# A change to a kernel

A Trainium2 kernel in Tile. Each change is traced through the code before it is run; then its result is given, and at the end why.

## The reference

~~~python
import math
import jax, jax.numpy as jnp
from jax import lax
import numpy as np
D_MODEL = 2048
BATCH = 1
SEQ = 1024
DEPTH = 1
D_MIX = D_MODEL
SB_HEADS = 8
SB_HEAD_DIM = 128
SB_WIDTH = SB_HEADS * SB_HEAD_DIM
DF_HEADS = 8
DF_QK_DIM = 64
DF_V_DIM = 2 * DF_QK_DIM
DF_WIDTH = DF_HEADS * DF_V_DIM
ROPE_DIM = DF_QK_DIM // 4
ROPE_THETA = 500000.0
PLE_DIM = 256
Q_BLOCK = 128
NORM_EPS = 1e-6
SUBLN_EPS = 1e-5
LAMBDA_STD = 0.1
IN_SIZES = (SB_WIDTH, SB_WIDTH, SB_WIDTH, SB_WIDTH,
            DF_HEADS * 2 * DF_QK_DIM, DF_HEADS * 2 * DF_QK_DIM,
            DF_WIDTH, DF_WIDTH)
IN_COLS = sum(IN_SIZES)
kernel_name = "hybrid_stickbreak_diffattn_ple"
def rmsnorm(x, g, eps=NORM_EPS):
    xf = x.astype(jnp.float32)
    y = xf * lax.rsqrt(jnp.mean(xf * xf, axis=-1, keepdims=True) + eps)
    return (y * g.astype(jnp.float32)).astype(x.dtype)
def partial_rope(x, pos):
    half = ROPE_DIM // 2
    inv_freq = ROPE_THETA ** (-jnp.arange(0, ROPE_DIM, 2, dtype=jnp.float32) / ROPE_DIM)
    ang = pos.astype(jnp.float32)[:, None] * inv_freq[None, :]
    cos = jnp.cos(ang)[:, None, None, :].astype(x.dtype)
    sin = jnp.sin(ang)[:, None, None, :].astype(x.dtype)
    x1 = x[..., :half]
    x2 = x[..., half:ROPE_DIM]
    rot = jnp.concatenate([x1 * cos - x2 * sin, x2 * cos + x1 * sin], axis=-1)
    return jnp.concatenate([rot, x[..., ROPE_DIM:]], axis=-1)
def stick_breaking_attention(q, k, v):
    B, S, H, Dh = q.shape
    nb = S // Q_BLOCK
    scale = Dh ** -0.5
    kpos = jnp.arange(S)
    qb = q.reshape(B, nb, Q_BLOCK, H, Dh).transpose(1, 0, 2, 3, 4)
    def block(args):
        qi, bi = args
        z = jnp.einsum('bqhd,bkhd->bhqk', qi, k).astype(jnp.float32) * scale
        qpos = bi * Q_BLOCK + jnp.arange(Q_BLOCK)
        mask = kpos[None, :] < qpos[:, None]
        log_not_beta = jnp.where(mask, -jax.nn.softplus(z), 0.0)
        later = lax.cumsum(log_not_beta, axis=3, reverse=True) - log_not_beta
        w = jnp.where(mask, jnp.exp(jax.nn.log_sigmoid(z) + later), 0.0)
        return jnp.einsum('bhqk,bkhd->bqhd', w.astype(v.dtype), v)
    out = lax.map(block, (qb, jnp.arange(nb)))
    return out.transpose(1, 0, 2, 3, 4).reshape(B, S, H, Dh)
def differential_attention(q, k, v, lam):
    B, S, H, _, dq = q.shape
    nb = S // Q_BLOCK
    scale = dq ** -0.5
    kpos = jnp.arange(S)
    qb = q.reshape(B, nb, Q_BLOCK, H, 2, dq).transpose(1, 0, 2, 3, 4, 5)
    def block(args):
        qi, bi = args
        s = jnp.einsum('bqhcd,bkhcd->bhcqk', qi, k).astype(jnp.float32) * scale
        qpos = bi * Q_BLOCK + jnp.arange(Q_BLOCK)
        mask = kpos[None, :] <= qpos[:, None]
        pr = jax.nn.softmax(jnp.where(mask, s, -jnp.inf), axis=-1)
        a = pr[:, :, 0] - lam * pr[:, :, 1]
        return jnp.einsum('bhqk,bkhd->bqhd', a.astype(v.dtype), v)
    out = lax.map(block, (qb, jnp.arange(nb)))
    return out.transpose(1, 0, 2, 3, 4).reshape(B, S, H, v.shape[-1])
def setup_inputs(seed: int = 0) -> dict:
    key = jax.random.key(seed)
    ks = jax.random.split(key, 16)
    f32 = jnp.float32
    nrm = lambda k, shape, scale: jax.random.normal(k, shape, f32) * scale
    return {
        "x": nrm(ks[0], (BATCH, SEQ, D_MODEL), 1.0),
        "p": nrm(ks[1], (DEPTH, BATCH, SEQ, PLE_DIM), 1.0),
        "norm_mix_g": 1.0 + nrm(ks[2], (DEPTH, D_MODEL), 0.02),
        "w_in": nrm(ks[3], (DEPTH, D_MODEL, IN_COLS), D_MODEL ** -0.5),
        "lambda_q1": nrm(ks[4], (DEPTH, DF_QK_DIM), LAMBDA_STD),
        "lambda_k1": nrm(ks[5], (DEPTH, DF_QK_DIM), LAMBDA_STD),
        "lambda_q2": nrm(ks[6], (DEPTH, DF_QK_DIM), LAMBDA_STD),
        "lambda_k2": nrm(ks[7], (DEPTH, DF_QK_DIM), LAMBDA_STD),
        "subln_g": 1.0 + nrm(ks[8], (DEPTH, DF_V_DIM), 0.02),
        "w_out": nrm(ks[9], (DEPTH, D_MIX, D_MODEL), D_MIX ** -0.5),
        "norm_ple_g": 1.0 + nrm(ks[10], (DEPTH, D_MODEL), 0.02),
        "w_ple_gate": nrm(ks[11], (DEPTH, D_MODEL, D_MODEL), D_MODEL ** -0.5),
        "w_ple_proj": nrm(ks[12], (DEPTH, PLE_DIM, D_MODEL), PLE_DIM ** -0.5),
        "norm_final_g": 1.0 + nrm(ks[13], (D_MODEL,), 0.02),
    }
def reference(x, p, norm_mix_g, w_in, lambda_q1, lambda_k1, lambda_q2, lambda_k2, subln_g,
              w_out, norm_ple_g, w_ple_gate, w_ple_proj, norm_final_g):
    B, S, _ = x.shape
    pos = jnp.arange(S)
    split_at = [int(v) for v in np.cumsum(IN_SIZES)[:-1]]
    h = x
    for i in range(DEPTH):
        lambda_init = 0.8 - 0.6 * math.exp(-0.3 * i)
        hn = rmsnorm(h, norm_mix_g[i])
        proj = hn @ w_in[i]
        sb_q, sb_k, sb_v, sb_g, df_q, df_k, df_v, df_g = jnp.split(proj, split_at, axis=-1)
        sb_shape = (B, S, SB_HEADS, SB_HEAD_DIM)
        sb_out = stick_breaking_attention(sb_q.reshape(sb_shape), sb_k.reshape(sb_shape),
                                          sb_v.reshape(sb_shape)).reshape(B, S, SB_WIDTH)
        qk_shape = (B, S, DF_HEADS, 2, DF_QK_DIM)
        dq = partial_rope(df_q.reshape(qk_shape), pos)
        dk = partial_rope(df_k.reshape(qk_shape), pos)
        lam = (jnp.exp(jnp.sum(lambda_q1[i] * lambda_k1[i]).astype(jnp.float32))
               - jnp.exp(jnp.sum(lambda_q2[i] * lambda_k2[i]).astype(jnp.float32))
               + lambda_init)
        df_out = differential_attention(dq, dk, df_v.reshape(B, S, DF_HEADS, DF_V_DIM), lam)
        df_out = rmsnorm(df_out, subln_g[i], SUBLN_EPS) * (1.0 - lambda_init)
        df_out = df_out.reshape(B, S, DF_WIDTH)
        mixed = jnp.concatenate([sb_out * jax.nn.silu(sb_g), df_out * jax.nn.silu(df_g)], axis=-1)
        h = h + mixed @ w_out[i]
        gate = jax.nn.sigmoid(rmsnorm(h, norm_ple_g[i]) @ w_ple_gate[i])
        h = h + gate * (p[i] @ w_ple_proj[i])
    return rmsnorm(h, norm_final_g)
_drawn_inputs = setup_inputs
def setup_inputs(seed=0):
    import zlib
    import numpy as np
    out = dict(_drawn_inputs(seed))
    spreads = {}
    factors = {'norm_mix_g': 3.93,
     'lambda_k1': 6.312,
     'lambda_q2': 6.707,
     'subln_g': 69.371,
     'norm_ple_g': 200.0,
     'norm_final_g': 21.283,
     'p': 3.172,
     'w_ple_gate': 4.517,
     'w_ple_proj': 3.175}
    for name, (base, spread) in spreads.items():
        noise = np.random.default_rng([zlib.crc32(name.encode()), seed]).standard_normal(out[name].shape)
        drawn = base * np.exp(spread * noise) if base else spread * noise
        out[name] = __import__('jax').numpy.asarray(drawn.astype(out[name].dtype))
    for name, factor in factors.items():
        out[name] = (out[name] * factor).astype(out[name].dtype)
    return out
~~~

## The kernel

This version passes the check below. Parts that the changes do not touch are left out, as marked.

~~~python
import math
from collections import deque
from contextlib import ExitStack
from functools import partial
import numpy as np
import concourse.bass as bass
import concourse.tile as tile
from concourse import mybir
from concourse import bacc as _bacc
from concourse.bass_utils import run_bass_kernel_spmd
F32 = mybir.dt.float32
F32R = mybir.dt.float32r
BF16 = mybir.dt.bfloat16
U16 = mybir.dt.uint16
AF = mybir.ActivationFunctionType
ALU = mybir.AluOpType
AX = mybir.AxisListType
P = 128
D = 2048
S = 1024
HALF = 512
NK = D // P
H = 8
SB_SCALE = 128.0 ** -0.5
DF_SCALE = 64.0 ** -0.5
ORDER = [hd for j in range(8) for hd in (H + j, j)]
NVG = 2 * H
EARLY = ORDER[-2:]
KT = [2 * pc + k2 + 8 * kh for pc in range(4) for k2 in range(2) for kh in range(2)]
EPS = 1e-6
SUB_EPS = 1e-5
PRIO = 300
GVT = 1, 2, 3, 4, 5, 6, 7, 8, 14, 15, 16, 17
# ... lines 34 to 54 stand in the diff
LAM0 = 0.8 - 0.6 * math.exp(0.0)
NEG = -1.0e30
def build(nc, tc, ap):
    with ExitStack() as ctx:
        _body(ctx, nc, tc, ap)
def _body(ctx, nc, tc, ap):
    PSUM = bass.MemoryType.PSUM
    const = ctx.enter_context(tc.tile_pool(name="const", bufs=1))
    xp = ctx.enter_context(tc.tile_pool(name="xp", bufs=1))
    wp = ctx.enter_context(tc.tile_pool(name="wp", bufs=2))
    ev = ctx.enter_context(tc.tile_pool(name="ev", bufs=1))
    pp = ctx.enter_context(tc.tile_pool(name="pp", bufs=2, space=PSUM))
    dram = ctx.enter_context(tc.tile_pool(name="dram", bufs=1, space=bass.MemoryType.DRAM))
    V, G, A, T = nc.vector, nc.gpsimd, nc.scalar, nc.tensor
    gvec = const.tile([P, 3, NK], F32, name="gvec", tag="gvec")
    A.dma_start(gvec, ap["gvec"])
    ident = const.tile([P, P], F32, name="ident", tag="ident")
    masks = const.tile([P, P], BF16, name="masks", tag="masks")
    subg = const.tile([P, 1], F32, name="subg", tag="subg")
    lamv = ev.tile([P, 4, 64], F32, name="lamv", tag="sm", bufs=5)
    onesr = const.tile([P, P], F32R, name="onesr", tag="onesr")
    ones = onesr.bitcast(F32)
    G.memset(ones, 1.0 / P)
    eps6 = const.tile([P, 1], F32, name="eps6", tag="eps6")
    G.memset(eps6, EPS)
    eps5 = const.tile([P, 1], F32, name="eps5", tag="eps5")
    G.memset(eps5, SUB_EPS)
    lsum = const.tile([P, 2], F32, name="lsum", tag="lsum")
    lam = const.tile([P, 1], F32, name="lam", tag="lam")
    LOGS, SIGS = "natural_log_exp_and_others", "sigmoid_and_others"
    wide = []
    qzs = {}
    nqz = [0]
    def consts_late():
# ... lines 89 to 96 left out
        A.activation(out, ms, AF.Ln, bias=eps_t[:, 0:1], scale=scale)
        A.activation(out, out, AF.Exp, scale=-0.5)
# ... lines 99 to 107 left out
        def add(self, t, eng=G):
            if self.first:
                A.activation(self.acc, t, AF.Square)
                self.first = False
            else:
                s = ev.tile([P, HALF], F32, name="sq", tag=self.sq[0], bufs=self.sq[1])
                A.activation(s, t, AF.Square)
                lastadd[0] = eng.tensor_tensor(self.acc, self.acc, s, op=ALU.add)
# ... lines 116 to 129 left out
    def split_scaled(kt, src, gcol, place=None):
# ... lines 131 to 133 left out
        if gcol is None:
            lastx[0] = A.copy(h, src)
# ... lines 136 to 155 left out
    def wprep(wsrc, pc, half, hd, by_halves=False, raw=None, low=None):
# ... lines 157 to 160 left out
        stored = low is not None
        if not stored:
            low = wp.tile([P, 2, 2, 2, P], F32R, name="wlo", tag="wlo")
        lo = low
# ... lines 165 to 168 left out
        def split(o):
            side.later(1, lambda: A.copy(hi[:, o], raw[:, o]))
            if not stored:
                side.later(side.wlo, partial(lows, o))
# ... lines 173 to 177 left out
        return hi, lo if stored else [lo[:, 0], lo[:, 1]], partial(part, slice(1, 2))
    class Stream:
# ... lines 180 to 195 left out
        def prep(self, **kw):
            if self.raws:
                kw["raw"] = self.raws.popleft()
            if self.lows and self.lows[0][0] == len(self.todo):
                kw["low"] = self.lows.popleft()[1]
# ... lines 201 to 213 left out
    class Side:
# ... lines 215 to 219 left out
        def add(self, steps):
            self.q = sorted(self.q + [(self.now + t, fn) for t, fn in steps], key=lambda e: e[0])
# ... lines 222 to 225 left out
        def later(self, dt, fn):
            if self.written:
                self.add([(dt - 1, fn)])
            else:
                fn()
# ... lines 231 to 233 left out
    side = Side()
# ... lines 235 to 265 left out
    def mixed(half, hd, t):
# ... lines 267 to 278 left out
        if half == 1:
            side.later(TICK["neg"], negated)
# ... lines 281 to 288 left out
    def attention(at, pz, half, hd, q, qz, K, KL, VV, sg, vg, rcol):
        sb = hd < H
        seam = ("mid_" if half else "end_") if hd in ORDER[-2:] else ""
        def tk(nm):
            return TICK.get(seam + nm, TICK[nm])
# ... lines 294 to 304 left out
        def scores(c, rb):
            z = pz.tile([P, S], F32, name="z", tag="z")
            rs = slice(rb * P, rb * P + P)
            for ki, k in enumerate(K):
# ... lines 309 to 314 left out
                elif side_by_side:
                    T.matmul(o, q[:, c, rs], k[:, c, 3 * P:], start=True, stop=True)
                elif sb:
# ... lines 318 to 332 left out
            side.later(tk("sb_stick")[0], masked)
            return z
        def weights(rb, c):
# ... lines 336 to 338 left out
            if sb:
# ... lines 340 to 353 left out
                for dt, fn in zip(tk("sb_stick")[1:], (one, two, three)):
                    side.later(dt, fn)
                return
            def top():
                mx = at.tile([P, 1], F32, name="mx", tag="mx", bufs=8)
                add = wide[0][:, 0:nkey - off]
                if rb == 3:
                    V.tensor_tensor(wide[1][:, 0:P], z[:, 2 * P:3 * P], add[:, 0:P], op=ALU.add)
                    add = wide[1][:, 0:nkey - off]
                V.tensor_tensor_reduce(z[:, vw], z[:, vw], add, -DF_SCALE, 3.0e38, ALU.add, ALU.min, mx)
                side.later(tk("df_soft")[1], partial(one, mx))
            def one(mx):
                et = at.tile([P, S], F32, name="et", tag="pt") if c else row_block("et", rb)
                if c == 0:
                    es[rb, 2] = at.tile([P, 2], F32, name="l", tag="l", bufs=8)
                l = es[rb, 2]
                A.activation(et[:, vw], z[:, vw], AF.Exp, bias=mx[:, 0:1], scale=-1.0, accum_out=l[:, c:c + 1])
                es[rb, c] = et, l[:, c:c + 1]
            def inverse():
                l = es[rb, c][1]
                V.reciprocal(es[rb, 2], es[rb, 2])
                V.tensor_tensor(l, l, lam, op=ALU.mult)
            def two():
                et, l = es[rb, c]
                A.activation(et[:, vw], et[:, vw], AF.Copy, scale=l[:, 0:1])
            def three():
                et, l = es[rb, 1]
                e0, r0 = es[rb, 0]
                V.scalar_tensor_tensor(e0[:, vw], e0[:, vw], r0[:, 0:1], et[:, vw], op0=ALU.mult, op1=ALU.subtract)
                ws[rb] = e0
            side.later(tk("df_soft")[0], top)
            if c:
                side.later(tk("df_inv"), inverse)
                side.later(tk("df_soft")[2], two)
                side.later(tk("df_soft")[3], three)
        def values():
            v = at.tile([P, 2, 4, P], F32R, name="v", tag="v")
            whole = ev.tile([P, 4, P], F32, name="vw", tag="xt", bufs=4)
            words = whole.bitcast(U16).rearrange("p a (b c) -> p a b c", c=2)
# ... lines 393 to 404 stand in the diff
            tp = pp.tile([P, 2, 2 * P], F32, name="tp", tag="t")
            for j in range(2):
                for b in range(2):
                    if g0 + j < 2 * pr + b:
                        continue
                    T.transpose(tp[:, j, b * P:(b + 1) * P], ws[2 * pr + b][:, (g0 + j) * P:(g0 + j + 1) * P], ident)
            wh = at.tile([P, 2, 2 * P], F32R, name="awh", tag="awh")
            wl = at.tile([P, 2, 2 * P], F32R, name="awl", tag="awl")
            with tc.high_priority(offset=PRIO if sb else 0):
                parts(pr, g, tp, wh, wl)
        def parts(pr, g, tp, wh, wl):
            lead = None
            o = slice(0, 2)
            if g == 0:
                lead = at.tile([P, 2, P], F32R, name="lead", tag="lead")
                wjs[pr, g] = [lead, (wh[:, 1, :], wl[:, 1, :])]
                o = slice(1, 2)
            else:
                wjs[pr, g] = [(wh[:, j, :], wl[:, j, :]) for j in range(2)]
            def high():
                if g == 0:
                    A.copy(lead[:, 0], tp[:, 0, 0:P])
                A.copy(wh[:, o, :], tp[:, o, :])
            def low():
                if g == 0:
                    V.tensor_tensor(lead[:, 1], tp[:, 0, 0:P], lead[:, 0].bitcast(F32), op=ALU.subtract)
                V.tensor_tensor(wl[:, o, :], tp[:, o, :], wh[:, o, :].bitcast(F32), op=ALU.subtract)
            side.later(tk("parts")[0], high)
            side.later(tk("parts")[1], low)
        def mix(pr, g):
            if g == 0:
                avs[pr] = pp.tile([P, 4, P], F32, name="av", tag="t")
            av4 = avs[pr]
# ... lines 438 to 460 left out
            side.later(tk("sums")[0], lambda: A.copy(sm[:, 1, :], av4[:, 3, :]))
# ... lines 462 to 467 left out
            side.later(tk("sums")[1], summed)
            if sb or pr == 0:
                return
            def squared():
# ... lines 472 to 476 left out
                A.copy(sqh, sq)
                sqs[0] = both, sq, sqh
            def low():
# ... lines 480 to 483 left out
            side.later(tk("squared")[0], squared)
            side.later(tk("squared")[1], low)
        def norm():
# ... lines 487 to 499 left out
            side.later(TICK["norm"][0], roots)
            side.later(TICK["norm"][1], step)
# ... lines 502 to 504 left out
        def tick(k):
            return TICK[seam + k] if seam else TICK[k]
        gap = tick("gap")[half]
        if sb:
            t0 = tick("turn") + 2 * tick("lag") - 64
            ss, t1, tv = [[t0 - tick("lag") + t] for t in tick("sb_scores")], t0 + tick("sb_turn")[half] - 15, tick("sb_v")
        else:
            t0 = tick("turn") - 32
            ss = [[t0 + t for t in tick("df_scores")[2 * rb:2 * rb + 2]] for rb in range(4)]
            t1, tv = t0 + tick("df_turn")[half], t0 + tick("df_v")
        steps = [(t, partial(weights, rb, c)) for rb, ts in enumerate(ss) for c, t in enumerate(ts)]
        steps.append((tv, values))
        for pr, t, n in ((0, t0, n0), (1, t1, n1)):
            for g in range(n):
                if g:
                    steps.append((t + gap * g, partial(mix, pr, g - 1)))
                steps.append((t + gap * g, partial(turn, pr, g)))
            steps.append((t + gap * n, partial(mix, pr, n - 1)))
        if not sb:
            steps.append((t0 - 21.5, partial(A.preload_act_table_set, LOGS)))
            steps.append((t0 + 12, partial(A.preload_act_table_set, SIGS)))
            if half == 0 and hd == ORDER[-2]:
                steps.append((t0 + tick("df_norm") - 2.1, partial(A.preload_act_table_set, LOGS)))
            steps.append((t0 + tick("df_norm"), norm))
        return steps
    with tc.tile_pool(name="at", bufs=2) as at, tc.tile_pool(name="pz", bufs=2, space=PSUM) as pz:
# ... lines 531 to 547 left out
        class Seven:
            def __init__(self, w, n):
# ... lines 550 to 552 left out
                self.made, self.late, self.slot = [], 0, 0
# ... lines 554 to 556 left out
                self.extra, self.pause, self.ticks, self.chore = (), (), False, None
# ... lines 558 to 565 left out
            def split(self, nm, i, hi, lo, gain=None, raw=None, apart=False):
                raw = lo.bitcast(F32) if raw is None else raw
                if gain is None:
                    A.copy(hi, raw)
                else:
                    A.activation(hi, raw, AF.Copy, scale=gain)
                def low():
# ... lines 573 to 577 left out
                if apart:
                    self.soon.append((self.slot + 1, low))
                else:
                    low()
# ... lines 582 to 593 left out
            def load(self, u, parts=((0, slice(0, 4 * P)), (1, slice(0, 4 * P))), between=None):
# ... lines 595 to 605 left out
                def cast(k=slice(0, 2), f=slice(0, 4 * P)):
                    A.copy(hi[:, k, f], raw[:, k, f])
                    V.tensor_tensor(lo[:, k, f], raw[:, k, f], hi[:, k, f].bitcast(F32), op=ALU.subtract)
                return cast, fetch
            def begin(self):
# ... lines 611 to 614 left out
                for n, (ph, u) in enumerate(self.units):
                    for nm, fn in self.sources(n):
                        self.todo.append(((u, ph, nm), nm == "S4", fn, partial(self.wload, n + 2, 22) if nm == "S4" else None))
            def wload(self, n, *bs):
# ... lines 619 to 624 left out
                elif n < len(self.units):
# ... lines 626 to 655 left out
            def whigh(self):
# ... lines 657 to 668 left out
                else:
                    A.copy(t[:, 0], src)
# ... lines 671 to 686 left out
            def flush(self):
# ... lines 688 to 690 left out
                while self.soon:
                    self.slot += 1
                    self.due()
            def due(self):
                fns = [fn for n, fn in self.soon if n <= self.slot]
                self.soon = [e for e in self.soon if e[0] > self.slot]
                for fn in fns:
                    fn()
            def step(self):
                self.slot += 1
                if self.slot not in self.pause:
                    self.whigh()
                    self.wlow()
                if self.slot in self.extra:
# ... lines 705 to 707 left out
                if self.chore:
                    self.chore(self.slot)
                for _ in range(3 if len(self.xq) > 8 and not self.calm else 2):
                    e = next((e for e in self.xq if e[0] <= self.slot), None)
# ... lines 712 to 781 left out
        todo = deque([partial(split1, 1, i) for i in range(4)])
        todo.insert(2, partial(cast0, *parts[2]))
        todo.append(partial(cast1, *parts[2]))
        for i in range(4):
            todo.extend(combine(i))
            todo.extend(partial(divide, nm, i) for nm in (("S2", "S1", "S4") if i < 2 else ("S2", "S1")))
        todo.extend(partial(divide, "S3", i) for i in range(4))
# ... lines 789 to 793 left out
        for u in range(0, NVG, 2):
            aa = [pp.tile([P, HALF], F32, name="pa", tag="acc", bufs=2) for _ in range(2)]
            for i in range(2):
# ... lines 797 to 800 left out
                A.copy(s1, aa[i])
# ... lines 802 to 818 left out
            for i in range(2):
                gv.product(u + i, 0, "A12", aa[i], False)
                o = ftile()
                A.copy(o, aa[i])
# ... lines 823 to 867 left out
        def load_x(nm, i):
# ... lines 869 to 871 left out
            if src:
# ... lines 873 to 875 left out
                return partial(gv.split, nm, i, hi, lo, gcol(src[1]), raw, True)
            nc.sync.dma_start(lo.bitcast(F32), xcomb_d[("S1", "S2", "S3", "S4").index(nm), i])
            return partial(gv.split, nm, i, hi, lo, gcol(ka) if nm == "S3" else None, None, True)
# ... lines 879 to 887 left out
                    V.tensor_tensor(ssa[hf], ssa[hf], t, op=ALU.add)
            return fn
        X1 = {}
        def load_x1(i):
            kt = KT[8 + i]
            hi = xp.tile([P, HALF], F32R, name=f"xh{kt}", tag=f"xh{kt}")
            lo = xp.tile([P, HALF], F32R, name=f"xl{kt}", tag=f"xl{kt}")
            nc.sync.dma_start(lo.bitcast(F32), h_d[1, kt])
            def fn():
                A.activation(hi, lo.bitcast(F32), AF.Copy, scale=gcol(kt))
                gv.lastx = V.scalar_tensor_tensor(lo, lo.bitcast(F32), gcol(kt), hi.bitcast(F32), op0=ALU.mult, op1=ALU.subtract)
                X1[kt] = hi, lo
            return fn
        def after(u, ph, nm):
            if u < NVG - 1:
                return
            if ph == 0:
                gv.xq.extend((gv.slot + 2, load_x(nm, i)) for i in range(4))
            elif nm in ("S2", "S4"):
                gv.xq.extend((gv.slot + 2, load_x1(i + (4 if nm == "S4" else 0))) for i in range(4))
        gv.after = after
        gv.free = {12: stream.ahead, 21: stream.ahead}
        gv.extra, gv.pause = TICK["gvx"]
        chores = deque()
        for u in range(8):
            chores.extend((ap["w_out"][u, 0, k][:, 0], wout_d[u, k, 0], wout_d[u, k, 1]) for k in range(2))
        for hd in EARLY:
            for pc in range(4):
                chores.extend((ap["w_in"][hd][pc][:, o].rearrange("p a b c -> p (a b c)"), None, wlo_d[hd, pc][:, o].rearrange("p a b c -> p (a b c)")) for o in range(2))
        work, done = [], []
        rows = deque((kt, hf) for kt in range(NK) for hf in (1, 0))
        fetched = deque()
        def chore(slot):
# ... lines 921 to 941 stand in the diff
                V.tensor_tensor(lo, raw, hi.bitcast(F32), op=ALU.subtract)
                done.append(((hi, lo), hi_d, lo_d))
        gv.chore = chore
        prod = gv.prod
        def rest_of(st_, first):
            u, ph, b, c, s1, u2 = st_
            nm, o_, t, hf, blk = ("A22", b, s1, 0, 0) if first else ("S4", c, u2, 1, 1)
            prod(u, ph, nm, o_, False)
            o = ftile()
            V.tensor_tensor(o, o_, t, op=ALU.add)
            if ph and first:
                V.tensor_tensor(o, o, parts_of[u][hf], op=ALU.add)
                finished(o, hf, u)
            else:
                vput(o, ph, hf, blk, u)
        rstds, halves, totals = {}, {}, {}
        def split_sum(hf):
            high, low = halves[hf] = [ev.tile([P, HALF], F32R, name=nm, tag="xt", bufs=4) for nm in ("ssah", "ssal")]
            A.copy(high, ssa[hf])
            V.tensor_tensor(low, ssa[hf], high.bitcast(F32), op=ALU.subtract)
        def total(hf):
            ps = totals[hf] = pp.tile([P, HALF], F32, name="ssps", tag="acc", bufs=2)
            high, low = halves[hf]
            T.matmul(ps, onesr, high, start=True, stop=False)
            T.matmul(ps, onesr, low, start=False, stop=True)
        steps = {}
        def root(hf):
            A.activation(ssa[hf], totals[hf], AF.Ln, bias=eps6[:, 0:1], scale=1.0 / NK)
            A.activation(ssa[hf], ssa[hf], AF.Exp, scale=-0.5)
            rstds[hf] = ssa[hf]
        def refined(hf, i):
            if i == 0:
                steps[hf] = ev.tile([P, HALF], F32, name="nt", tag="xt", bufs=4)
            t, ps, r = steps[hf], totals[hf], ssa[hf]
            if i == 0:
                V.scalar_tensor_tensor(t, ps, EPS * NK, r, op0=ALU.add, op1=ALU.mult)
            elif i == 1:
# ... lines 979 to 989 stand in the diff
                t = at.tile([P, 2, HALF], F32, name="part", tag="qz")
                parts_of[u] = [t[:, i, :] for i in range(2)]
            else:
                parts_of[u] = [ev.tile([P, HALF], F32, name="part", tag="xt", bufs=4) for _ in range(2)]
            for hf in (1, 0):
                nc.sync.dma_start(parts_of[u][hf], vg_d[hf, 0, u])
        def finished(o, hf, u):
            V.tensor_tensor(o, o, ssa[hf], op=ALU.mult)
            planes = parts_of[u][hf].bitcast(U16)
            words = o.bitcast(U16).rearrange("p (a b) -> p a b", b=2)
            def divided():
                for c in range(2):
                    A.copy(planes[:, c * HALF:(c + 1) * HALF], words[:, :, c])
                G.dma_start(vt_d[hf, u], planes)
            gv.soon.append((gv.slot + 1, divided))
        late = deque(partial(divide, "S4", i) for i in (2, 3))
        prev = None
        for ph in range(2):
            for u in range(NVG):
                last = ph == 1 and u == NVG - 1
                early = ph == 0 and u in s1s
                s1 = s1s.pop(u) if early else ev.tile([P, HALF], F32, name="s1", tag="sq", bufs=2)
                if ph:
                    a = pp.tile([P, HALF], F32, name="pa", tag="acc", bufs=2)
                    prod(u, ph, "A11", a, True)
                    A.copy(s1, a)
                    rest_of(prev, True)
                    load_parts(u)
                elif not early:
                    nc.sync.dma_start(s1, vgpart_d[u])
                if ph == 0 and u % 3 == 0 and u < NVG - 1:
                    b, c = [pp.tile([P, HALF], F32, name="pb", tag="acc", bufs=2) for _ in range(2)]
                else:
# ... lines 1023 to 1035 left out
                    prod(u, ph, "S3", b, False)
                    u3 = at.tile([P, HALF], F32, name="u3", tag="sg", bufs=3)
                    V.tensor_tensor(u3, b, s1, op=ALU.add)
                    return u3
                if ph:
                    rest_of(prev, False)
                    p2()
                    if last:
                        u3 = p3()
                        c = pz.tile([P, 2, HALF], F32, name="pc", tag="z")[:, 0, :]
                    prod(u, ph, "S1", c, True)
                else:
                    if prev:
                        rest_of(prev, True)
                    prod(u, ph, "S1", c, True)
                    if prev:
                        rest_of(prev, False)
                if not last:
                    u3 = p3()
                o = ftile()
                V.tensor_tensor(o, c, u3, op=ALU.add)
                vput(o, ph, 0, 1, u)
                prev = u, ph, b, c, s1, u2
                if ph and u < 8:
                    A.dma_start(h_d[1, KT[8 + u]], xsrc(1, KT[8 + u]))
                if ph == 0 and u < 4:
                    one, two = visit(u)
                    gv.xq.extend([(gv.slot + 3, one), (gv.slot + 5, two)])
                if ph == 0 and u in (4, 5, 6):
                    gv.xq.extend((gv.slot + 3, load_x(nm, i)) for i in ((0,), (1,), (2, 3))[u - 4] for nm in ("A11", "A12"))
        rest_of(prev, True)
        stream.prep()
        rest_of(prev, False)
        for i in range(4):
# ... lines 1070 to 1075 stand in the diff
            for j in range(4):
                T.matmul(ps[:, j:j + 1], rstds[hf][:, j * P:j * P + P], ones[:, 0:1], start=True, stop=True)
            def fn():
                for i, c in enumerate((-SB_SCALE, SB_SCALE)):
                    V.tensor_scalar(rcols[hf][:, i, :], ps, c, None, op0=ALU.mult)
            side.later(1, fn)
        def rope_of(hf):
            cs = at.tile([P, 2, HALF], F32, name="cs", tag="cs", bufs=1)
            G.dma_start(cs, ap["rope"][:, :, hf * HALF:hf * HALF + HALF])
            return cs
        def scale_rope(hf, cs):
            (V if hf else G).tensor_tensor(cs, cs, rstds[hf].unsqueeze(1).to_broadcast([P, 2, HALF]), op=ALU.mult)
        for hf in range(2):
            rcols[hf] = const.tile([P, 2, 4], F32, name=f"rcol{hf}", tag=f"rcol{hf}")
        wide.append(ev.tile([P, S], BF16, name="wide", tag="sq", bufs=2))
        G.memset(wide[0][:, P:], 0.0)
        G.dma_start(wide[0][:, 0:P], ap["masks"][:, 1, :])
        wide.append(at.tile([P, 5 * P], F32, name="wide3", tag="st"))
        G.memset(wide[1], 0.0)
        X0 = {}
        def load_x0(kt):
            hi = xp.tile([P, HALF], F32R, name=f"xh{kt}", tag=f"xh{kt}")
            lo = xp.tile([P, HALF], F32R, name=f"xl{kt}", tag=f"xl{kt}")
            nc.sync.dma_start(lo.bitcast(F32), h_d[0, kt])
            def split():
                A.activation(hi, lo.bitcast(F32), AF.Copy, scale=gcol(kt))
                V.scalar_tensor_tensor(lo, lo.bitcast(F32), gcol(kt), hi.bitcast(F32), op0=ALU.mult, op1=ALU.subtract)
                X0[kt] = hi, lo
            return split
        op = Seven(lambda u, ph, k: ap["w_out"][u, ph, k], 8)
        op.lasta = [None, None]
        tw_d = dram.tile([8, 2, P, 2, HALF], F32, name="tw_d", tag="tw_d")
        hcomb_d = dram.tile([4, 8, P, HALF], F32, name="hcomb_d", tag="hcomb_d")
# ... lines 1109 to 1111 left out
        def load_operand(ph, nm, i, eng=nc.sync):
# ... lines 1113 to 1122 left out
            return partial(op.split, nm, i, hi, lo, apart=ph > 0)
# ... lines 1124 to 1131 left out
        def gate_operand(nm, i, eng):
# ... lines 1133 to 1144 left out
            return partial(op.split, "g" + nm, i, hi, lo, gain, apart=True)
        def gate_loads(nm, i0, n=4, eng=nc.sync):
            e = [(op.slot + (3 if nm in ("A11", "A12") else GLAT.get(nm, 2)), gate_operand(nm, i0 + j, eng)) for j in range(n)]
# ... lines 1148 to 1157 left out
        def row_squares(hf, o):
# ... lines 1159 to 1169 left out
            def add():
                V.tensor_tensor(t, t, t0, op=ALU.add)
                add_squares(2 * hf, t)
            op.soon.append((op.slot + 1, add))
# ... lines 1174 to 1177 left out
        def put(o, ph, hf, ch):
            if ph:
                G.dma_start(h_d[hf, ch], o)
                op.soon.append((op.slot + 2, partial(row_squares, hf, o)))
            else:
                G.dma_start(h_d[hf, ch], o, accum_op=ALU.add)
        def after(u, ph, nm):
            if u == 7 and ph == 0:
                op.xq.extend((op.slot + 2, load_operand(1, nm, i)) for i in range(4))
            elif u == 7:
# ... lines 1188 to 1190 left out
        op.after = after
        op.extra = TICK["opx"]
        prod, product, wload, xq = op.prod, op.product, op.wload, op.xq
        def operands(nm, *at_):
            for i, (t0, t1) in enumerate(at_):
                def load(i=i, lag=t1 - t0):
                    side.add([(lag, load_operand(0, nm, i))])
# ... lines 1198 to 1204 left out
        def last_steps():
            for nm in ("A11", "A12", "S2", "S4", "S1", "S3", "A22"):
                operands(nm, *TICK[nm])
            raw, high, low, st, cs_ = (wp, "wraw"), (wp, "whi"), (wp, "wlo"), (at, "st"), (at, "cs")
            ring = raw, raw, cs_, high, low, high, low, raw, raw, cs_, high, low, high, low, st, st
            first_of = [(u + i, k) for u in range(0, 8, 2) for k in range(2) for i in range(2)]
            for (u, k), t0, place in zip(first_of, TICK["wf"], ring):
                weights_first(u, k, t0, *place)
            side.add(zip(TICK["begun"], (begun, op.whigh, led, led, led)))
# ... lines 1214 to 1221 left out
        side.add([(24, partial(scale_rope, 1, cs)), (27, partial(rcol_of, 1)), (29, partial(rcol_of, 0))])
        qzt = at.tile([P, 2, HALF], F32R, name="qz", tag="qz")
        G.memset(qzt.bitcast(F32), 0.0)
        for half in (1, 0):
            X = X0 if half == 0 else X1
            for hd in ORDER:
# ... lines 1228 to 1238 left out
                if half == 1 and hd == ORDER[-1]:
                    def swap(pc):
                        for i, kt in enumerate((pc * 2, pc * 2 + 8, pc * 2 + 1, pc * 2 + 9)):
                            side.add([(TICK["x0"][pc][i], load_x0(kt))])
                    side.add([(8 * pc + TICK["x0_at"][pc], partial(swap, pc)) for pc in range(4)])
# ... lines 1244 to 1256 left out
                if sb:
                    def taken(c, acc=acc, qk=qk, rstd=rstd, store_k=store_k):
                        if c == 0:
                            t = at.tile([P, 2, HALF], F32R, name="q", tag="q")
                            f = f32t("qk")
                            A.copy(f, acc[c])
                        else:
                            t = at.tile([P, 2, HALF + P], F32R, name="k", tag="k")
                            f = f32t("qk")
                            if seam == "mid_":
                                A.copy(f, acc[c])
# ... lines 1268 to 1271 left out
                        def low():
# ... lines 1273 to 1275 left out
                        side.later(TICK["sb_split"][0], lambda: A.copy(t[:, 0, :HALF], f))
                        side.later(TICK["sb_split"][1], low)
                    if half == 0 and hd == ORDER[-1]:
                        last_steps()
                else:
                    def taken(c, acc=acc, qk=qk, store_k=store_k, cs=cs):
# ... lines 1282 to 1288 left out
                        A.copy(f, acc[c])
                        qk[c] = t
                        rows = [(slice(64 * b, 64 * b + 64), slice(64 - 64 * b, 128 - 64 * b)) for b in range(2)]
                        def high():
                            for b, (r, ro) in enumerate(rows):
                                A.copy(t[r, b, :HALF], f[r])
                                if c == 0:
                                    A.copy(other[r, b, :], f[r])
                                else:
                                    A.copy(t[ro, b, :HALF], f[r])
                        def low(b):
                            r, ro = rows[b]
# ... lines 1301 to 1306 left out
                        def ends():
                            for b, (r, ro) in enumerate(rows):
                                for rr in (r, ro):
                                    A.copy(t[rr, b, HALF:], other[r, 0, 3 * P:].bitcast(F32))
                        steps = [lambda: V.stream_shuffle(sw, f, SWAP),
# ... lines 1312 to 1314 left out
                                 high, partial(low, 0), partial(low, 1)] + [ends] * c
                        side.add(zip(TICK[seam + "qk"[c] + "_turn"], steps))
                side.add([(t, partial(taken, c)) for c, t in enumerate(TICK[seam + "taken"])])
# ... lines 1318 to 1321 left out
                if half == 0:
# ... lines 1323 to 1329 left out
                    side.add([(TICK["kv"], load_kv)])
                    K.append(k2)
                    VV.append(v2)
                side.add([(t, fn) for t, fn in zip(TICK["sb_vg" if sb else "df_vg"],
                                                   (load_vg, partial(normed, 1), gate, gated))])
                side.add(attention(at, pz, half, hd, q, qz, K, KL, VV, sg, vg, rcols[half]))
                if half == 1 and hd == ORDER[-2]:
                    cs = rope_of(0)
                    side.add([(TICK["cs"], partial(scale_rope, 0, cs))])
# ... lines 1339 to 1344 left out
        for u in range(0, 8, 2):
            for nm in ("A11", "A12"):
                if nm == "A11":
                    aa = []
                for i in range(2):
# ... lines 1350 to 1354 left out
                    A.copy(o, aa[i])
# ... lines 1356 to 1404 left out
        def second_diffs(u, ks):
# ... lines 1406 to 1418 left out
            op.soon.append((op.slot + 1, store))
            return t2
        gate_weights = []
        for u in range(8):
            for nm in ("A11", "A12"):
                for ks in range(2):
                    gate_weights.append(((u, "g" + nm, ks), False, lambda u=u, nm=nm, ks=ks: raws[u, nm][ks],
                                         partial(first_load, u + 1, nm, ks)))
        for u in range(8):
            for nm in ("S2", "S1", "S4"):
                for ks in range(2):
                    fn = {"S2": partial(second_diffs, u, ks), "S1": lambda u=u, ks=ks: raws[u % 2, ks, 11], "S4": lambda u=u, ks=ks: raws[u % 2, ks, 22]}[nm]
                    gate_weights.append(((u, "g" + nm, ks), nm == "S4", fn, partial(second_hook, u, ks) if nm == "S4" else None))
        for u in range(8):
            for nm in ("S3", "A22"):
                for ks in range(2):
                    gate_weights.append(((u, "g" + nm, ks), False, lambda u=u, nm=nm, ks=ks: raws[u, nm][ks],
                                         partial(last_load, u + 1, nm) if ks else None))
# ... lines 1437 to 1457 left out
        def rest_of(st_, first):
# ... lines 1459 to 1464 left out
            if (ph, hf, ch) == (1, 1, 15):
                hi, lo = op.places(GPLACE["A12"][7], "gA12")
                op.soon.append((op.slot + 1, partial(op.split, "gA12", 7, hi, lo, gvec[:, 1, 15:16], o, True)))
            if ph == 1:
                hrows[u, hf] = o
                if not first:
                    lag = {6: 10, 7: 7}.get(u, 1)
                    op.soon.extend((op.slot + lag + i, fn) for i, fn in enumerate(sums(u, hq, hrows.pop((u, 0)), hrows.pop((u, 1)))))
# ... lines 1473 to 1479 left out
        def embedding(half):
            ph, pl = [at.tile([P, 2, HALF], F32R, name=nm, tag="qz") for nm in ("ph", "pl")]
            emb[half] = ph, pl
            for k in range(2):
                praw = praws.pop(0)
                A.copy(ph[:, k, :], praw)
# ... lines 1486 to 1492 left out
        def plew(u, c, tag="awh"):
            if u < 8:
                wr = pws.pop((u, c))
                w = at.tile([P, 2, 2, P], F32R, name="pwhl", tag=tag)
                A.copy(w[:, 0], wr)
# ... lines 1498 to 1506 left out
        for ph in range(2):
            for u in range(8):
# ... lines 1509 to 1515 left out
                if ph:
                    a = pp.tile([P, HALF], F32, name="pa", tag="acc", bufs=2)
                    prod(u, ph, "A11", a, True)
                    A.copy(s1, a)
                    if prev:
                        rest_of(prev, True)
                elif not early:
# ... lines 1523 to 1561 left out
                if last:
                    hi, lo = op.places(GPLACE["A11"][7], "gA11")
                    op.soon.append((op.slot + 1, partial(op.split, "gA11", 7, hi, lo, gvec[:, 1, 7:8], hq[:, 0, :], True)))
# ... lines 1565 to 1572 left out
                if ph == 0 and 1 <= u < 5:
                    for nm, i in (("A11", u - 1), ("A12", u - 1)):
                        xq.append((op.slot + 3, load_operand(1, nm, i, A)))
# ... lines 1576 to 1592 left out
        def norm(tiles):
            out, high, low = tiles
            ps = pp.tile([P, HALF], F32, name="ssps", tag="t")
            T.matmul(ps, onesr, high, start=True, stop=False)
            T.matmul(ps, onesr, low, start=False, stop=True)
# ... lines 1598 to 1606 left out
            op.soon.extend([(op.slot + 1, roots), (op.slot + 2, step)])
        def load_sums(half, tags):
# ... lines 1609 to 1612 left out
            def split():
                total, high = r
                V.tensor_tensor(total, total, high.bitcast(F32), op=ALU.add)
                r.append(at.tile([P, HALF], F32R, name="suml", tag="sg", bufs=3))
                A.copy(high, total)
                V.tensor_tensor(r[2], total, high.bitcast(F32), op=ALU.subtract)
            op.soon.append((op.slot + TICK["sumlag"], split))
# ... lines 1620 to 1625 left out
        def gating1(u, c, o, z):
# ... lines 1627 to 1634 left out
            op.soon.extend([(op.slot + 1, lambda: A.activation(o, o, AF.Sigmoid)), (op.slot + 2, gate), (op.slot + 3, squared)])
        pa = {}
        def p1(u):
# ... lines 1638 to 1643 left out
            A.copy(s1, pa[u])
# ... lines 1645 to 1786 left out
        def final1(ch, u_):
# ... lines 1788 to 1793 left out
            if u_ < 5:
                op.soon.append((op.slot + 3, fn))
# ... lines 1796 to 1798 left out
        def gating0(u, c, o, z):
# ... lines 1800 to 1804 left out
            def squared():
                if u == 0 and c == 1:
                    A.activation(s2, t, AF.Square)
                else:
                    A.activation(o, t, AF.Square)
                    op.soon.append((op.slot + 1, lambda: V.tensor_tensor(s2, s2, o, op=ALU.add)))
                A.activation(t, t, AF.Copy, scale=gvec[:, 2, u + 8 * c:u + 8 * c + 1])
            op.soon.extend([(op.slot + 1, lambda: A.activation(o, o, AF.Sigmoid)), (op.slot + 2, gate), (op.slot + 3, squared)])
# ... lines 1813 to 1830 left out
        for u in range(6):
# ... lines 1832 to 1846 left out
            elif u == 1:
# ... lines 1848 to 1920 left out
        def root():
            rstd_from(ms[0], 1.0 / NK, eps6, EPS, r0, rt[:, TQ[0]])
# ... lines 1923 to 1980 left out
        root()
# ... lines 1982 to 2087 left out
~~~

## The check

Each version is built for the chip and then run in the instruction-level simulator with its race detector on. The run must end, and the outputs must be finite and agree with the reference within bounds. A version can fail by a data race, a semaphore race, a deadlock, NaN or inf, wrong values, a read of memory that it has not written, or a refusal by the build. The simulator fills memory that was never written with NaN and refuses most reads of bytes that still belong to an earlier tile. Tile gives a tile its slot at its first write; tiles of one tag take their slots in the order in which the code first writes them, while other ready work may be reordered; a deadlock over slots is found when the kernel is built.

## Change 1, to the kernel above

~~~diff
--- before.py
+++ after.py
@@ -34,21 +34,21 @@
 GLAT = {'S4': 4, 'S1': 4, 'S2': 4, 'S3': 3}
 TICK = {
     "neg": 2, "cs": 27, "x0_at": (7, 7, 8, 7), "end_df_soft": (1, 1.5, 4.5, 5.5), "df_inv": 4, "mid_df_inv": 2.7,
-    "end_df_inv": 4.5, "sumlag": 2, "gvx": ((22, 27), (80, 85)), "chore": (85, 0, 0), "rows": 19, "opx": (8, 12), "turn": 76, "lag":
+    "end_df_inv": 4.5, "sumlag": 2, "gvx": ((22, 27), (80, 85)), "chore": 86, "rows": 25, "opx": (8, 12), "turn": 76, "lag":
     15, "gap": (4, 6), "parts": (1, 2), "vparts": (2, 3), "sums": (0, 2), "squared": (3, 4.5), "norm": (1, 4), "df_scores":
-    (-20, -16, -13, -8, -4, 0, 4, 8), "df_turn": (19, 19), "df_v": -6, "df_norm": 44.5, "sb_scores": (-2, 5.5, 13.5, 22),
+    (-20, -16, -13, -8, -4, 0, 4, 8), "df_turn": (19, 19), "df_v": -15.5, "df_norm": 44.5, "sb_scores": (-2, 5.5, 13.5, 22),
     "sb_turn": (32, 36), "sb_v": 19, "df_soft": (1, 1.5, 4, 5.5), "sb_stick": (1, 1, 3, 5.5), "taken": (28, 31), "sb_split":
-    (1, 2), "kv": 9, "df_vg": (25, 42, 58, 59.5), "sb_vg": (4, 16, 24, 25.5), "q_turn": (-1.0, 5.5, 5, 6.5, 10, 12,
+    (1, 2), "kv": 9, "df_vg": (20, 42, 58, 59.5), "sb_vg": (4, 16, 24, 25.5), "q_turn": (-1.0, 5.5, 5, 6.5, 10, 12,
     13.5), "k_turn": (-4.5, 8, 8.5, 10, 13.5, 15, 16, 17.5), "x0": ((3, 5, 13, 12), (6, 7, 14, 15), (5, 6, 14, 16), (5, 5,
     13, 11)), "A11": ((11.5, 12.5), (9.6, 16), (9.5, 21), (10.1, 23.5)), "A12": ((18.6, 33), (17.7, 31), (18.0, 35), (18.6,
     37)), "S2": ((28.5, 42), (25.6, 43), (33.0, 62), (29.6, 62)), "S4": ((35.5, 64), (38.5, 70), (44.5, 78), (45.5, 78.5)),
     "S1": ((56.5, 70), (58.5, 70), (58.0, 76), (75.5, 85)), "S3": ((76, 88), (89.5, 97), (89.6, 99), (86.5, 95)), "A22":
     ((88, 101), (91, 107), (72, 107), (103, 110)), "wf": (18, 21.5, 22, 25, 25.5, 33, 33.5, 38, 42, 46, 50, 54, 58, 62, 66,
     70), "begun": (86.5, 91.5, 93.5, 94.5, 93.5), "mid_turn": 76, "mid_lag": 17, "mid_gap": (4, 7), "mid_df_scores": (-20,
-    -16, -9, -8.5, -1, -0.5, 4, 8), "mid_df_turn": (19, 17), "mid_df_v": -6, "mid_df_norm": 44.5, "mid_sb_scores": (-3, 5,
+    -16, -9, -8.5, -1, -0.5, 4, 8), "mid_df_turn": (19, 17), "mid_vparts": (1, 2), "mid_df_v": 0.5, "mid_df_norm": 44.5, "mid_sb_scores": (-3, 5,
     12.5, 21), "mid_sb_turn": (32, 36), "mid_sb_v": 18, "mid_taken": (28, 31), "mid_q_turn": (-1.5, 4.5, 4.5, 5.5, 9.5,
     11.5, 12.5), "mid_k_turn": (-1.5, 8, 8.5, 9, 13.5, 15, 16, 17.5), "end_turn": 76, "end_lag": 15, "end_gap": (4, 6),
-    "end_df_scores": (-23, -16, -15, -8, -4, 0, 4, 8), "end_df_turn": (18.5, 19), "end_df_v": -6, "end_df_norm": 44.5,
+    "end_df_scores": (-23, -16, -15, -8, -4, 0, 4, 8), "end_df_turn": (18.5, 19), "end_df_v": -15.5, "end_df_norm": 44.5,
     "end_sb_scores": (-2, 6, 13.5, 22), "end_sb_turn": (32, 36), "end_sb_v": 19, "end_taken": (28, 31), "end_q_turn": (-1.0,
     5, 5, 6.5, 10, 12, 13.5), "end_k_turn": (-4.5, 8, 8.5, 10, 13.5, 15, 16, 17.5),
 }
@@ -393,12 +393,12 @@
             planes = vg[0].bitcast(U16).rearrange("p (c a b) -> p c a b", c=2, a=4)
             for c in range(2):
                 A.copy(words[:, :, :, c], planes[:, c])
-            side.later(TICK["vparts"][0], lambda: A.copy(v[:, 0], whole))
+            side.later(tk("vparts")[0], lambda: A.copy(v[:, 0], whole))
             def low():
                 V.tensor_tensor(v[:, 1], whole, v[:, 0].bitcast(F32), op=ALU.subtract)
                 if half == 1:
                     G.dma_start(v_d[hd], v.rearrange("p a b c -> p (a b c)"))
-            side.later(TICK["vparts"][1], low)
+            side.later(tk("vparts")[1], low)
             VV.insert(0, v)
         def turn(pr, g):
             g0 = 2 * (pr + g)
@@ -921,21 +921,22 @@
             q = slot - TICK["rows"]
             if q >= 0 and fetched and fetched[0][0] <= slot:
                 fetched.popleft()[1]()
-            if q >= 0 and rows and (q * 11) % 16 < 11:
+            if q >= 0 and rows and q % 5 < 4:
                 fetched.append((slot + 3, square(*rows.popleft())))
             if slot in joint:
                 joint.pop(slot)()
-            if slot % 3 == 0 and done:
+            at_ = (slot - TICK["chore"]) % 7 if slot >= TICK["chore"] else None
+            if at_ in (1, 4) and done:
                 (hi, lo), hi_d, lo_d = done.pop()
                 if hi_d is not None:
                     nc.sync.dma_start(hi_d.bitcast(F32), hi.bitcast(F32))
                 nc.sync.dma_start(lo_d.bitcast(F32), lo.bitcast(F32))
-            if slot % 3 == 0 and chores and slot >= TICK["chore"][0] and not TICK["chore"][1] <= slot < TICK["chore"][2]:
+            if at_ in (1, 4) and chores:
                 src, hi_d, lo_d = chores.popleft()
                 raw = ev.tile([P, HALF], F32, name="craw", tag="xt", bufs=4)
                 nc.sync.dma_start(raw, src)
                 work.append((raw, hi_d, lo_d))
-            elif slot % 3 == 2 and work:
+            elif at_ in (0, 3) and work:
                 raw, hi_d, lo_d = work.pop()
                 hi, lo = [ev.tile([P, HALF], F32R, name=nm, tag="xt", bufs=4) for nm in ("chi", "clo")]
                 A.copy(hi, raw)
@@ -979,11 +980,11 @@
                 V.scalar_tensor_tensor(t, t, -0.5 / NK, r, op0=ALU.mult, op1=ALU.mult)
             else:
                 V.scalar_tensor_tensor(r, t, 1.5, r, op0=ALU.add, op1=ALU.mult)
-        joint = {67: partial(split_sum, 1), 68: partial(split_sum, 0), 70: lambda: (total(1), total(0)), 71: partial(root, 1), 73: partial(root, 0)}
-        joint.update({72 + i: partial(refined, 1, i) for i in (0, 2)})
-        joint[73] = lambda: (refined(1, 1), root(0))
-        joint.update({75 + i: partial(refined, 0, i) for i in range(3)})
-        joint[79] = consts_late
+        joint = {71: partial(split_sum, 1), 72: partial(split_sum, 0), 74: lambda: (total(1), total(0)), 75: partial(root, 1)}
+        joint.update({76 + i: partial(refined, 1, i) for i in (0, 2)})
+        joint[77] = lambda: (refined(1, 1), root(0))
+        joint.update({79 + i: partial(refined, 0, i) for i in range(3)})
+        joint[88] = consts_late
         parts_of = {}
         def load_parts(u):
             if u:
@@ -1070,6 +1071,7 @@
             X1[KT[i]], X1[KT[4 + i]] = gv.XC["A11", i], gv.XC["A12", i]
         side.written = True
         side.add([(t, gv.xq.popleft()[1]) for t in GVT[-len(gv.xq):]])
+        side.add([(t, partial(chore, TICK["chore"] + 7 * 15 + k)) for t, k in ((4, 3), (7, 4), (12, 7), (15, 8))])
         rcols = {}
         def rcol_of(hf):
             ps = pp.tile([P, 4], F32, name="rcps", tag="t")
~~~

### Trace

1. Diff inventory.
 - TICK: `"chore"` becomes the integer 86 and `"rows"` becomes 25. `df_v` and `end_df_v` become -15.5, `mid_df_v` becomes 0.5, the first number of `df_vg` becomes 20, and `mid_vparts` is new. The tags involved are `v`, `xt` and the tile loaded by `load_vg`.
 - `values`: `TICK["vparts"]` becomes `tk("vparts")`.
 - `chore`: there is a new row rhythm (`q % 5 < 4`) and a 7-slot chore period (`at_`), with `xt` tiles and the DRAM tensors `wout_d` and `wlo_d`.
 - `joint`: the row-sum steps and `consts_late` move. They use `acc` PSUM tiles, `xt` tiles and `ssa`.
 - Four late `chore` calls are added through `side.add`.

2. Lookups. `tk` is `TICK.get(seam + nm, TICK[nm])`, and `values` sits inside `attention`, so the name resolves. `mid_vparts` gives (1, 2), while `end_` falls back to (2, 3). `tick("df_v")` indexes `TICK[seam + k]`, and both seam keys exist. The printed uses of `TICK["chore"]` all treat it as an integer now.

3. Does `values` still run after its load and before its consumer? For df, t0 = 76 - 32 = 44. The load is at tick 20 and `values` at 44 - 15.5 = 28.5 (before: 25 and 38). In the mid seam `values` is at 44.5, and its parts follow through `later`, which schedules `dt - 1` ahead, so they fall at about 44.5 and 45.5. The first `mix` is at t0 + gap = 48 in mid and at 48 or 50 elsewhere. The first reader of `VV[0]` comes after `VV.insert(0, v)` and after both halves of `v` are written.

4. Does the earlier `v` overfill its tag (pool `at`, 2 slots)? The passes of `8 * pc` suggest about 32 ticks per head. A df `v` lives from 28.5 to at most t1 + gap·n1, about 75. The sb head starts 32 later and writes its `v` at 32 + 19 = 51, living to about 103. The next df writes at 64 + 28.5 = 92.5, by which time the first df `v` is done. In the mid seam the writes are at 44.5 and 32 + 18 = 50, in the same order. Two slots suffice.

5. The tile of `load_vg` is requested 5 ticks earlier. Its tag is in omitted lines, so its ring cannot be formed in full. For `vg[0]` the printed span 20 to 28.5 is shorter than 25 to 38, and in mid it is 20 to 44.5, overlapping the sb load at 36, as the old df span to 38 also did. At most two are live in either case. The gate part is left open, with no printed line against it.

6. Are all row squares in before the sums are split? 32 rows are popped at q = 0-3, 5-8, ..., 35-38. The first is at slot 25 and the last at 25 + 38 = 63. Each runs 3 slots later, so the last runs at 66. At most three are outstanding, because each `popleft` comes before the append. The old pattern also had three in a row (q = 14, 15, 16). `split_sum` runs at 71 and 72, so `ssa` is complete.

7. Row-sum sequence: `split_sum` at 71 and 72; `total` for both at 74; `root(1)` at 75; refinements of half 1 at 76, 77 and 78; `root(0)` at 77; refinements of half 0 at 79, 80 and 81. The dictionary keys are distinct, and slot 77 combines two calls in a lambda, so nothing is overwritten or lost.

8. Do the `acc` totals collide with the loop's `acc` tiles (2 slots)? Phase 0 has five products per unit (`A12` and `A11` were done earlier). The first unit takes 3 slots and its last two products fall in the next unit, so unit u starts at 4 + 5(u - 1). `b, c` use `acc` when `u % 3 == 0`; the last such unit is 12, at 59-63, with its remaining products in unit 13 (64-68). Unit 15 is excluded by `u < NVG - 1`. Slot 74 is therefore clear. Phase 1's `a` is written at slot 79. The slot of `totals[1]` was last read by `refined(1, 0)` at 76, so `a` takes that one. `totals[0]` is last read at 79, before the next `a` at about 86. No cycle forms, and Tile orders the bank's reuse.

9. Is `ssa` final before `finished` multiplies by it? Half 1 is final at 78, before phase 1 starts. Half 0 is final at 81, and its first `finished` is in `rest_of` of unit 0, called in unit 1 at about 87. The half-1 call is in omitted lines, but it needs `parts_of`, loaded after slot 80. The order holds.

10. `xt` (4 slots). The four `ssah`/`ssal` tiles are read at 74, before `nt` at 76. `nt` of half 0 is live from 79 to 81 and meets the two `part` tiles of unit 0 from about 80, so three are live. The first `craw` is at 87 and `chi`/`clo` at 89, the same slots as before (87 % 3 == 0, 89 % 3 == 2). The `part` tiles end at 88 with `divided`.

11. Chore rhythm: 16 + 16 = 32 chores. Slots 87 (load), 89 (split), 90 (store, load), 93 (split), 94 (store, load). Each load is followed by a split and then a store before the next load, so `work` and `done` hold one entry each. A middle period starting at 135 gives load 136, split 138, store and load 139, split 142. Two per 7 slots puts load 31 in period 15, at 86 + 105 + 1 = 192.

12. Does slot 192 exist? 16 × 5 + 16 × 7 = 80 + 112 = 192 products. If each `prod` makes one step, the final `S4` is 192. The old placement of the totals (slot 70, between 68 and 79) agrees with this count, although the stepping line is omitted. At 192 chore 30 is stored and 31 loaded.

13. Late calls, 191 + k: k = 3 is slot 194 (at_ 3), splitting 31. k = 4 is 195, storing 31 and loading 32. k = 7 is 198 (at_ 0), splitting 32. k = 8 is 199 (at_ 1), storing 32. Ticks 4, 7, 12 and 15 keep that order. `joint` has no such keys, and `rows` and `fetched` are empty. All of `wlo_d` for `EARLY` and all of `wout_d` are therefore written. Their printed consumers, the last two heads and `last_steps`, come far later. The DMAs land before reuse through Tile's tracked dependences; the Trainium skill's DMA page says that queue order alone would not ensure it.

14. `consts_late` moves from 79 to 88. Its body is mostly omitted. The printed readers of `ident` and `lam` are in `attention`, after slot 192.

15. Weighing. The riskiest new access is the read of the last `wlo_d` blocks, which depends on slot 192 and the four late calls. The line with `(4, 3), (7, 4), (12, 7), (15, 8)` closes it exactly for 32 chores. The second risk is the `acc` reuse at 79, closed by `refined(1, 0)` at 76. The omitted ring of `load_vg` leaves some doubt. The forecast is that the kernel will pass.

Verdict before the run: it passes the check (chance of passing: 83 in 100).

### Result

The version passed the check. It also gave the right result on a Trainium2 chip.

## Why change 1 passed

A near version produced NaN or inf:

~~~text
NonfiniteError: wlo_d_86 has 131072 nan elements, 100%
~~~

From that version to this one:

~~~diff
--- before.py
+++ after.py
@@ -1072,4 +1072,5 @@
         side.written = True
         side.add([(t, gv.xq.popleft()[1]) for t in GVT[-len(gv.xq):]])
+        side.add([(t, partial(chore, TICK["chore"] + 7 * 15 + k)) for t, k in ((4, 3), (7, 4), (12, 7), (15, 8))])
         rcols = {}
         def rcol_of(hf):
~~~

The place most likely to break was the end of the chore list. It holds 16 + 16 = 32 chores, loaded two per seven slots from 86, so the 31st loads at 86 + 105 + 1 = 192. By the product count the loop ends there: 80 + 112 = 192, one slot per product, though the stepping line is left out.

The added `side.add` calls `chore` at slots 194, 195, 198 and 199. These split 31, store 31 and load 32, split 32, and store 32.

The near version lacks only that line. Chores 31 and 32 are the two `o` blocks of the last `EARLY` head at `pc` 3. Each block is 128 × 512 elements, so the two make 131072, exactly the `wlo_d_86` count at 100%. Nothing wrote those two blocks of that DRAM tile, and the simulator fills unwritten memory with NaN. That 100% also fits a loop ending before slot 195, where block 31 would have been stored.

The rule is from the code and the checker: every queued chore must reach its store before its tile is read. The line that reads the stored low parts is left out. The near version was not run on a chip.

The trace in hindsight. Steps 11 to 13 decided it, and the near message bears out their count. Step 3 is false at "the first `mix` is at t0 + gap = 48 in mid": `mid_` occurs only with half 1, where `mid_gap` gives 7, so it is 44 + 7 = 51. The margin after 45.5 is wider than stated. Step 4's "about 75" and 32 ticks per head rest on the left-out `n1` and a guess. Step 13 calls the consumers of `wlo_d` and `wout_d` printed, but the lines that read those tiles are left out. Step 5's ring, step 12's one slot per product and step 14's `consts_late` body also rest on left-out lines. The pass settles these doubts for the simulator, and the chip run gave the right result.

To carry over. When a paced work queue inside a fixed-length loop is slowed, count the slots to the last item's store, not its load, and check that calls after the loop finish every stage for whatever remains.
